# A change to a kernel

A Trainium2 kernel in Tile for eight cores. Each change is traced through the code before it is run; then its result is given, and at the end why.

## The inputs

From the reference program:

~~~python
D_MODEL = 1024
BATCH = 1
SEQ = 512
DEPTH = 2
CHUNK = 64
Q_BLOCK = 128
NORM_EPS = 1e-6
ROPE_THETA = 500000.0
A_HEADS = 8
A_KV_HEADS = 2
A_HEAD_DIM = 64
IDX_HEADS = 4
IDX_DIM = 64
TOPK_MAX = 256
ROT_DIM = A_HEAD_DIM // 4
B_HEADS = 8
B_HEAD_DIM = 64
B_LEFT_CHUNKS = 8
B_MAX_REL = 128
C_HEADS = 4
C_HEAD_DIM = 128
C_CONV = 4
A_WIDTH = A_HEADS * A_HEAD_DIM
A_KV_WIDTH = A_KV_HEADS * A_HEAD_DIM
B_WIDTH = B_HEADS * B_HEAD_DIM
C_WIDTH = C_HEADS * C_HEAD_DIM
BRANCH_WIDTH = 512
N_BRANCH = 3
IN_SPLITS = (A_WIDTH, A_KV_WIDTH, A_KV_WIDTH, IDX_HEADS * IDX_DIM, IDX_DIM, IDX_HEADS, A_WIDTH,
             B_WIDTH, B_WIDTH, B_WIDTH, B_WIDTH,
             C_WIDTH, C_WIDTH, C_WIDTH, C_HEADS, C_HEADS, C_WIDTH, C_WIDTH,
             N_BRANCH * D_MODEL)
IN_WIDTH = sum(IN_SPLITS)
kernel_name = 'hybrid_dsa_chunkattn_mlstm_block'
_drawn_inputs = setup_float32
def setup_float32(seed: int = 0) -> dict:
    key = jax.random.key(0)
    ks = jax.random.split(key, 13)
    f32 = jnp.float32
    x = jax.random.normal(ks[0], (BATCH, SEQ, D_MODEL), f32)
    norm_g = 1.0 + 0.01 * jax.random.normal(ks[1], (DEPTH, D_MODEL), f32)
    w_in = jax.random.normal(ks[2], (DEPTH, D_MODEL, IN_WIDTH), f32) * D_MODEL ** -0.5
    b_in = 0.01 * jax.random.normal(ks[3], (DEPTH, IN_WIDTH), f32)
    f_bias = jax.random.uniform(ks[4], (DEPTH, C_HEADS), f32, 3.0, 6.0)
    conv_w = jax.random.normal(ks[5], (DEPTH, C_CONV, 2 * C_WIDTH), f32) * C_CONV ** -0.5
    conv_b = 0.01 * jax.random.normal(ks[6], (DEPTH, 2 * C_WIDTH), f32)
    rel_bias = 0.1 * jax.random.normal(ks[7], (DEPTH, B_HEADS, 2 * B_MAX_REL + 1), f32)
    c_norm_w = 1.0 + 0.01 * jax.random.normal(ks[8], (DEPTH, C_WIDTH), f32)
    w_branch = jax.random.normal(ks[9], (DEPTH, N_BRANCH, BRANCH_WIDTH, D_MODEL), f32) * BRANCH_WIDTH ** -0.5
    w_out = jax.random.normal(ks[10], (DEPTH, D_MODEL, D_MODEL), f32) * D_MODEL ** -0.5
    final_g = 1.0 + 0.01 * jax.random.normal(ks[11], (D_MODEL,), f32)
    return {'x': x, 'norm_g': norm_g, 'w_in': w_in, 'b_in': b_in, 'f_bias': f_bias, 'conv_w': conv_w,
            'conv_b': conv_b, 'rel_bias': rel_bias, 'c_norm_w': c_norm_w, 'w_branch': w_branch,
            'w_out': w_out, 'final_g': final_g}
def setup_float32(seed=0):
    import zlib
    import numpy as np
    out = dict(_drawn_inputs(seed))
    spreads = {}
    factors = {'norm_g': 4.762, 'conv_b': 8.0, 'rel_bias': 8.0, 'c_norm_w': 8.0, 'final_g': 5.656}
    for name, (base, spread) in spreads.items():
        noise = np.random.default_rng([zlib.crc32(name.encode()), seed]).standard_normal(out[name].shape)
        drawn = base * np.exp(spread * noise) if base else spread * noise
        out[name] = __import__('jax').numpy.asarray(drawn.astype(out[name].dtype))
    for name, factor in factors.items():
        out[name] = (out[name] * factor).astype(out[name].dtype)
    return out
def setup_inputs():
    return {k: jnp.asarray(v).astype(jnp.bfloat16) for k, v in setup_float32(0).items()}
~~~

## The kernel

This version passes the check below. Parts that the changes do not touch are left out, as marked.

~~~python
import numpy as np
from concourse import mybir
import concourse.bass as bass
from concourse.kernels.custom_comms.mesh import tile_mesh_allgather_device, tile_mesh_alltoall_device
G8 = [list(range(8))]
ALL = ("core_a", "core_b", "hbm")
BF = mybir.dt.bfloat16
F16 = mybir.dt.float16
F32 = mybir.dt.float32
ALU = mybir.AluOpType
ACT = mybir.ActivationFunctionType
AX = mybir.AxisListType
EPS = 1e-6
NEG = -1e30
# ... lines 15 to 21 left out
def _consts():
    half = 8
    inv = 1.0 / (500000.0 ** (np.arange(half, dtype=np.float32) * np.float32(2.0) / np.float32(16)))
    ang = np.arange(512, dtype=np.float32)[:, None] * inv[None, :].astype(np.float32)
    cos, sin = np.cos(ang).T.astype(np.float32), np.sin(ang).T.astype(np.float32)
    ch = np.ones((64, 512), np.float32)
    sh = np.zeros((64, 512), np.float32)
    ch[0:8] = cos; ch[8:16] = cos
    sh[0:8] = sin; sh[8:16] = sin
    cosq = np.concatenate([ch, np.ones((64, 512), np.float32)], 0)
    sinq = np.concatenate([sh, np.zeros((64, 512), np.float32)], 0)
    rot = np.zeros((128, 128), np.float32)
    for o in (0, 64):
        for i in range(8):
            rot[o + i + 8, o + i] = -1.0
            rot[o + i, o + i + 8] = 1.0
    ident = np.eye(128, dtype=np.float32)
    antid = ident[::-1].copy()
    k = np.arange(128)
    upper = (k[:, None] <= k[None, :]).astype(np.float32)
    ones = np.ones((128, 128), np.float32)
    pair = ((k[:, None] % 64) == (k[None, :] % 64)).astype(np.float32)
    packed = np.concatenate([cosq, sinq, pair, ident, antid, upper, ones, rot], 1)
    ci = np.stack([np.concatenate([ch, ch], 0)[:, 64 * c:64 * c + 64] for c in range(8)])
    si = np.stack([np.concatenate([sh, sh], 0)[:, 64 * c:64 * c + 64] for c in range(8)])
    own = np.concatenate([ci, si], 2)
    bm = np.zeros((2, 128, 4, 256), np.float32)
    for hf in range(2):
# ... lines 50 to 56 stand in the diff
    import ml_dtypes
    b16 = ml_dtypes.bfloat16
    return packed, own, bm.reshape(2, 128, 1024).astype(b16), adm.astype(b16)
def kernel(tc, ins, outs):
    nc = tc.nc
    out = outs[0]
    packed, own, bmv, admv = _consts()
    c_packed = nc.inline_tensor(packed, name="cpacked")
    c_own = nc.inline_tensor(own, name="cown")
    c_bm = nc.inline_tensor(bmv, name="cbm")
    c_adm = nc.inline_tensor(admv, name="cadm")
    pid = nc.partition_id()
    kvh = pid // 4
    hc = pid // 2
    half = pid % 2
    V, S, P, T = nc.vector, nc.scalar, nc.gpsimd, nc.tensor
    with tc.sbuf_pool(name="cst", bufs=1) as cp, tc.sbuf_pool(name="wt", bufs=2) as wp, \
            tc.sbuf_pool(name="wb", bufs=1) as wbp, tc.sbuf_pool(name="wk", bufs=1) as sp, \
            tc.sbuf_pool(name="wk2", bufs=2) as sp2, tc.psum_pool(name="ps", bufs=8) as pp:
        def bank(dtype=F32, shape=(128, 512)):
            return pp.tile(list(shape), dtype, name="ps", tag="ps")
        BRW = 1948
        SP = mybir.EngineType.SP
        xb = sp.tile([128, 512], BF, name="xb", tag="xbob")
        nc.sync.dma_start(out=xb[0:64, :], in_=ins["x"][0, :, 0:512])
        nc.scalar.dma_start(out=xb[64:128, :], in_=ins["x"][0, :, 512:1024])
        GN0 = wp.tile([128, 512], BF, name="GN")
# ... lines 84 to 87 left out
        PK = cp.tile([128, 512], F32, name="PK")
        PKE = cp.tile([128, 256], F32, name="PKE")
        nc.sync.dma_start(out=PKE[:], in_=c_packed[:, 1024:1280])
        nc.scalar.dma_start(out=PK[:], in_=c_packed[:, 1280:1792])
        PAIR, ID32 = [PKE[:, 128 * i:128 + 128 * i] for i in range(2)]
        ANT, UPP, ONE32, ROT = [PK[:, 128 * i:128 + 128 * i] for i in range(4)]
        ONEB = cp.tile([128, 128], BF, name="ONEB")
        V.memset(ONEB[:], 1.0)
        MH = cp.tile([128, 1], F32, name="MH")
        V.memset(MH[:], -0.5)
        ZER = cp.tile([128, 1], F32, name="ZER")
        V.memset(ZER[:], 0.0)
        BR = cp.tile([128, BRW], BF, name="BR")
        P.memset(BR[:], 0.0)
        YCS = cp.tile([128, 8, 64], F16, name="YCS")
        P.memset(YCS[:], 0.0)
        ISH = cp.tile([64, 2, 128], BF, name="ISH")
        P.memset(ISH[:], 0.0)
        OWN = cp.tile([128, 128], F32, name="OWN")
        ADM = cp.tile([64, 512], BF, name="ADM")
        CS = cp.tile([16, 1024], F32, name="CS")
        COSQ, SINQ = CS[:, 0:512], CS[:, 512:1024]
        BM = cp.tile([128, 1024], BF, name="BM")
# ... lines 111 to 116 stand in the diff
            D = nc.sync.dma_start
            D(out=ADM[:], in_=c_adm[bass.ds(pid, 1), :, :].rearrange("o p f -> (o p) f"))
            D(out=BM[:], in_=c_bm[bass.ds(half, 1), :, :].rearrange("o p f -> (o p) f"))
            P.tensor_copy(out=ID16[:], in_=ID32)
            P.tensor_copy(out=ANTB[:], in_=ANT)
            for a in range(2):
                P.tensor_copy(out=ISH[:, a, 64 * a:64 * a + 64], in_=ID32[0:64, 0:64])
        def gate(dst, src):
            S.copy(out=dst, in_=src)
        def load_a(l, W):
            w = ins["w_in"][l]
            b = ins["b_in"][l]
            D = nc.sync.dma_start
            if l:
                W["GN"] = wp.tile([128, 512], BF, name="GN")
                load_gn(W["GN"], ins["norm_g"][l], nc.sync)
            else:
                W["GN"] = GN0
            WI = wp.tile([128, 8, 388], BF, name="WI", bufs=1)
# ... lines 136 to 141 left out
            WQ = wp.tile([128, 8, 384], BF, name="WQ", bufs=1)
            WV = wp.tile([128, 8, 258], BF, name="WV", bufs=1)
            WC = wp.tile([128, 8, 512], BF, name="WC", bufs=1)
            WG = wp.tile([128, 8, 384], BF, name="WG", bufs=1)
            FB = wp.tile([128, 1], BF, name="FB")
            CV = wp.tile([128, 12], BF, name="CV")
            RB = wp.tile([1, 257], BF, name="RB")
            CN = wp.tile([128, 128], BF, name="CN")
            W.update(WI=WI, WQ=WQ, WV=WV, WC=WC, WG=WG, FB=FB, CV=CV, RB=RB, CN=CN)
# ... lines 151 to 194 left out
        def load_tail(l, W):
            D = nc.sync.dma_start
            WAB = wbp.tile([128, 8, 1024], BF, name="WAB")
            WCB = wbp.tile([128, 4, 1024], BF, name="WCB")
# ... lines 199 to 213 left out
        def rstd_of(x):
# ... lines 215 to 217 left out
            ps = bank()
            T.matmul(ps[:, 0:1], PAIR, ss[:], start=True, stop=True)
            ms = sp2.tile([128, 1], F32, name="ms")
            V.tensor_scalar(out=ms[:], in0=ps[:, 0:1], scalar1=1.0 / 1024, scalar2=EPS, op0=ALU.mult, op1=ALU.add)
            rs = sp2.tile([128, 1], F32, name="rs")
            P.tensor_tensor(out=rs[:], in0=ms[:], in1=MH[:], op=ALU.pow)
            return rs
        def norm_T(x, GN, hl_n):
            rs = rstd_of(x)
            h = sp.tile([128, 512], F32, name="h32", tag="TA")
            V.scalar_tensor_tensor(out=h[:], in0=x, scalar=rs[:], in1=GN[:], op0=ALU.mult, op1=ALU.mult)
            ps = bank()
            for b in range(4):
                T.transpose(ps[:, 128 * b:128 * b + 128], h[:, 128 * b:128 * b + 128], ID32)
            hown = sp.tile([128, 4, 2, 128], F16, name="hown")
            psv = ps[:].rearrange("p (b f) -> p b f", b=4)
            S.copy(out=hown[:, :, 0, :], in_=psv)
            V.tensor_tensor(out=hown[:, :, 1, :], in0=psv, in1=hown[:, :, 0, :], op=ALU.subtract)
            hT = [sp.tile([128, 8, 2, 128], F16, name=f"hT{b}") for b in range(4)]
            dst = [t[:] if hl_n == 2 else t[:, :, 0, :] for t in hT]
            src = [hown[:, b] if hl_n == 2 else hown[:, b, 0] for b in range(4)]
            pat = "R p h f -> S p R h f" if hl_n == 2 else "R p f -> S p R f"
            with tc.collective(replica_groups=G8, shared_outs=dst, sems=4, stream="h") as cc:
                inc = [cc.remote_dma_broadcast_einops(dst[b], src[b], remote_sem=cc.sems[b], repeat=pat) for b in range(4)]
                for b in range(4):
                    cc.wait_inc(cc.sems[b], inc[b], acquire=[dst[b]])
            return hown, hT
        cur = []
        def stage(n):
            if cur:
                cur.pop().__exit__(None, None, None)
            if n:
                c = nc.named_scope(n)
                c.__enter__()
                cur.append(c)
        def layer(l, W, Wn, x_cur, rest, tail):
            NHL = 2 if l == 0 else 1
# ... lines 255 to 261 stand in the diff
                return hT[b][:, R:R + n, hl, 64 * e:64 * e + 64] if n > 1 else hT[b][:, R, hl, 64 * e:64 * e + 64]
            stage("idx")
            psi = bank()
            for g in (2, 0, 1):
                for i, (b, e, hl) in enumerate(KO):
                    T.matmul(psi[:, 64 * g:64 * g + 64], W["WI"][:, 4 * e + b, 128 * g:128 * g + 128],
                             hown[:, b, hl, 64 * e:64 * e + 64], start=i == 0, stop=False)
                T.matmul(psi[:, 64 * g:64 * g + 64], BR[:, 1176 + 128 * g:1304 + 128 * g], ONEB[:, 0:64], start=False, stop=True)
            for i, (b, e, hl) in enumerate(KO):
                T.matmul(psi[0:64, 192:196], hown[:, b, hl, 64 * e:64 * e + 64], W["WI"][:, 4 * e + b, 384:388],
                         start=i == 0, stop=False)
            T.matmul(psi[0:64, 192:196], ONEB[:, 0:64], BR[:, 1560:1564], start=False, stop=True)
            xi = sp.tile([128, 3, 64], F32, name="xi")
            S.copy(out=xi[:], in_=psi[:, 0:192].rearrange("p (g t) -> p g t", g=3))
            iw = sp.tile([64, 4], F32, name="iw")
            S.mul(out=iw[:], in_=psi[0:64, 192:196], mul=1.0 / 16)
            psr = bank()
            T.matmul(psr[:, 0:192], ROT, xi[:].rearrange("p g t -> p (g t)"), start=True, stop=True)
            xr = sp.tile([128, 3, 64], F32, name="xr")
            xs = sp.tile([128, 3, 64], F32, name="xs")
            V.tensor_tensor(out=xr[:], in0=xi[:], in1=COSI.unsqueeze(1).to_broadcast([128, 3, 64]), op=ALU.mult)
            V.tensor_tensor(out=xs[:], in0=psr[:, 0:192].rearrange("p (g t) -> p g t", g=3),
                            in1=SINI.unsqueeze(1).to_broadcast([128, 3, 64]), op=ALU.mult)
            V.tensor_tensor(out=xr[:], in0=xr[:], in1=xs[:], op=ALU.add)
            ikT = sp.tile([128, 8, 64], F32, name="ikT")
            tile_mesh_allgather_device(tc, ikT[:], xr[:, 2, :], "R p f -> S p R f", replica_groups=G8, stream="k")
            if l == 0:
                gate(W["WV"][0:1, 0, 0:1], hT[0][0:1, 0, 0, 0:1])
                rest(0)
                gate(W["WC"][0:1, 0, 0:1], ikT[0:1, 0, 0:1])
                rest(1)
            else:
                gate(W["WCB"][0:1, 0, 0:1], ikT[0:1, 0, 0:1])
                for i in range(5):
                    tail(i)
            stage("colb")
            psb = bank()
# ... lines 299 to 306 left out
            BV = sp2.tile([128, 16], F32, name="BV")
            BVH = sp2.tile([128, 16], F32, name="BVH")
# ... lines 309 to 313 left out
            x32s, qk = [], [None, None]
# ... lines 315 to 335 left out
            VT = sp.tile([128, 4, 260], F16, name="VT")
            P.memset(VT[:, :, 256:257], 1.0)
            IF = sp.tile([128, 4, 2], F32, name="IF")
            def vproj(j):
# ... lines 340 to 346 left out
                S.copy(out=VT[:, j, 0:256], in_=ps[:, 0:256])
                S.copy(out=IF[:, j, :], in_=ps[:, 256:258])
            sc = sp.tile([64, 512], F32, name="sc")
            def score(h):
                stage("score")
                o = 64 * (h % 2)
                psl = bank()
                T.matmul(psl[0:64, :], xr[o:o + 64, h // 2, :], ikT[o:o + 64].rearrange("p r t -> p (r t)"), start=True, stop=True)
                if h == 0:
                    V.tensor_scalar(out=sc[:], in0=psl[0:64, :], scalar1=0.0, scalar2=iw[:, 0:1], op0=ALU.max, op1=ALU.mult)
                    V.tensor_tensor(out=sc[:], in0=sc[:], in1=ADM[:], op=ALU.add)
                else:
                    rl = sp2.tile([128, 512], F32, name="rl", tag="th")
                    S.activation(out=rl[0:64], in_=psl[0:64, :], func=ACT.Relu)
                    V.scalar_tensor_tensor(out=sc[:], in0=rl[0:64], scalar=iw[:, h:h + 1], in1=sc[:], op0=ALU.mult, op1=ALU.add)
            MK = sp.tile([64, 8, 512], BF, name="MK", tag="MK")
            def topk():
                wk_ = sp.tile([64, 512], F32, name="wk_")
                for r in range(16):
                    stage("topk")
                    m8 = sp2.tile([64, 8], F32, name="m8")
                    src = sc if r == 0 else wk_
                    V.max(out=m8[:], in_=src[:])
                    V.match_replace(out=wk_[:], in_to_replace=m8[:], in_values=src[:], imm_value=-3e38)
                    if r < 15:
                        yield
                stage("topk")
                msk = sp.tile([64, 512], BF, name="msk")
                V.tensor_scalar(out=wk_[:], in0=wk_[:], scalar1=-2e38, scalar2=NEG, op0=ALU.is_gt, op1=ALU.mult)
                V.tensor_tensor(out=msk[:], in0=wk_[:], in1=ADM[:], op=ALU.min)
                tile_mesh_allgather_device(tc, MK[:], msk[:], "R p f -> S p R f", replica_groups=G8, stream="m")
                yield
            tkg = topk()
            def tk(n):
                for _ in range(n):
                    next(tkg, None)
            def need(k1, k2):
# ... lines 384 to 412 stand in the diff
            ps = proj(W["WQ"], 128)
# ... lines 414 to 419 stand in the diff
            vproj(1)
            stage("qkp")
            qk_rope(1)
            vproj(2)
            vproj(3)
            need(9, 4)
            x16s = []
            def c_evac(g, ps):
                x16 = sp.tile([128, 515], F16, name=f"cx{g}")
                P.memset(x16[:, 0:3], 0.0)
                S.activation(out=x16[:, 3:515], in_=ps[:], func=ACT.Identity, bias=BC[:, 3 + g:4 + g])
                if g == 0:
                    xo = sp.tile([128, 259], F16, name="cxo")
                    P.tensor_copy(out=xo[:], in_=x16[:, bass.ds(half * 256, 259)])
                    x16 = xo
                x16s.append(x16)
            cqk = []
            def c_conv(g):
                stage("cconv")
                x16, N = x16s[g], (256, 512)[g]
                ps2 = bank()
                for kk in range(4):
                    T.matmul(ps2[:, 0:N], dgs[4 * g + kk][:], x16[:, kk:kk + N], start=kk == 0, stop=kk == 3)
                th = sp2.tile([128, 512], F32, name="th")
                S.activation(out=th[:, 0:N], in_=ps2[:, 0:N], func=ACT.Tanh, scale=0.5, bias=BVH[:, g:g + 1])
                y5 = sp2.tile([128, 512], F32, name="y5")
                S.activation(out=y5[:, 0:N], in_=ps2[:, 0:N], func=ACT.Identity, bias=BVH[:, 2 + g:3 + g],
                             scale=0.5 * (128 ** -0.5 if g == 0 else 1.0))
                r16 = sp.tile([128, 512], F16, name=f"cr{g}")
                P.tensor_tensor(out=th[:, 0:N], in0=th[:, 0:N], in1=y5[:, 0:N], op=ALU.mult)
                P.tensor_tensor(out=r16[:, 0:N], in0=th[:, 0:N], in1=y5[:, 0:N], op=ALU.add)
                cqk.append(r16)
            stage("cproj")
            ps = proj(W["WC"], 0)
            stage("cstat")
            fg = sp.tile([128, 4], F32, name="fg")
            V.tensor_scalar(out=fg[:], in0=IF[:, :, 1], scalar1=FBC[:, 0:1], scalar2=None, op0=ALU.add)
# ... lines 457 to 466 left out
            ps = proj(W["WC"], 128)
            c_evac(1, ps)
            stage("cstat")
            lf = sp.tile([128, 4], F32, name="lf")
            V.scalar_tensor_tensor(out=lf[:], in0=fg[:], scalar=0.0, in1=fa[:], op0=ALU.min, op1=ALU.subtract)
            lx = sp.tile([128, 4], F32, name="lx")
            V.memset(lx[:, 0:1], 0.0)
            V.tensor_tensor_scan(out=lx[:, 1:4], data0=ZER[:].to_broadcast([128, 3]), data1=lf[:, 0:3], initial=0.0, op0=ALU.add, op1=ALU.add)
            need(2, 3)
            c_conv(0)
            stage("cstat")
            psF = bank()
            T.matmul(psF[:, 0:4], UPP, lf[:], start=True, stop=False)
            T.matmul(psF[:, 0:4], ONE32, lx[:], start=False, stop=True)
            FC = sp.tile([128, 4], F32, name="FC")
            V.tensor_copy(out=FC[:], in_=psF[:, 0:4])
            GC = sp.tile([128, 4], F32, name="GC")
            V.tensor_tensor(out=GC[:], in0=IF[:, :, 0], in1=FC[:], op=ALU.subtract)
            DG = sp.tile([128, 4, 128], F32, name="DG", tag="TD")
            P.tensor_tensor(out=DG[:], in0=ID32.unsqueeze(1).to_broadcast([128, 4, 128]),
                            in1=GC[:].unsqueeze(2).to_broadcast([128, 4, 128]), op=ALU.mult)
            OG = sp.tile([128, 2, 128], F32, name="OG", tag="OG")
            ZG = sp.tile([128, 2, 128], F32, name="ZG")
            def oz(i2):
                stage("coz")
                ps = bank()
                for i, (b, e, hl) in enumerate(KT):
                    for a in range(2):
                        T.matmul(ps[64 * a:64 * a + 64, 0:256], hH[:, b, 2 * i2 + a, hl, 64 * e:64 * e + 64], W["WC"][:, 4 * e + b, 256:512], start=i == 0, stop=False)
                for a in range(2):
                    T.matmul(ps[64 * a:64 * a + 64, 0:256], ONEB[:, 0:64], BR[:, 920:1176], start=False, stop=True)
                th = sp2.tile([128, 256], F32, name="tho")
                S.activation(out=th[:], in_=ps[:, 0:256], func=ACT.Tanh, scale=0.5)
                S.copy(out=ZG[:, i2, :], in_=ps[:, 128:256])
                P.tensor_scalar(out=th[:], in0=th[:], scalar1=1.0, scalar2=0.5, op0=ALU.add, op1=ALU.mult)
                P.tensor_copy(out=OG[:, i2, :], in_=th[:, 0:128])
# ... lines 503 to 509 stand in the diff
            SZ = sp.tile([128, 512], F32, name="SZ")
            thz = sp2.tile([128, 512], F32, name="th")
            S.activation(out=thz[:], in_=psz[:], func=ACT.Tanh, scale=0.5, bias=BCH[:, 2:3])
            z5 = sp2.tile([128, 512], F32, name="y5")
# ... lines 514 to 537 stand in the diff
                V.scalar_tensor_tensor(out=jk[:], in0=MO[:, 128 * i:128 * i + 128], scalar=1.0, in1=ID32,
                                       op0=ALU.mult, op1=ALU.mult, accum_out=FL[:, i:i + 1])
            V.tensor_tensor(out=FL[:], in0=FL[:], in1=FO[:], op=ALU.add)
            V.tensor_scalar(out=FL[:], in0=FL[:], scalar1=-1.0, scalar2=80.0, op0=ALU.mult, op1=ALU.min)
            S.activation(out=FL[:], in_=FL[:], func=ACT.Exp)
            GDT = F32 if l == 0 else F16
            GS = sp.tile([128, 8, 192], GDT, name="GS")
            GR = sp.tile([128, 8, 192], GDT, name="GR")
            def gates():
                for s2 in range(4):
                    ps = bank()
                    for ss_ in range(2):
                        stage("gates")
                        R = 2 * s2 + ss_
                        for i, (b, e, hl) in enumerate(KT):
                            for dh in range(2):
                                T.matmul(ps[64 * dh:64 * dh + 64, 192 * ss_:192 * ss_ + 192], lhs_chunk(R, b, e, hl), W["WG"][:, 4 * e + b, 192 * dh:192 * dh + 192], start=i == 0, stop=False)
                        for dh in range(2):
                            T.matmul(ps[64 * dh:64 * dh + 64, 192 * ss_:192 * ss_ + 192], ONEB[:, 0:64], BR[:, 1564 + 192 * dh:1756 + 192 * dh], start=False, stop=True)
                        if ss_ == 1:
                            S.activation(out=GS[:, 2 * s2:2 * s2 + 2, :].rearrange("p s f -> p (s f)"), in_=ps[:, 0:384], func=ACT.Tanh, scale=0.5)
                            if s2 == 3:
                                tile_mesh_alltoall_device(tc, GR[:], GS[:], replica_groups=G8, stream="g")
                        yield
            gg = gates()
            def gt(n=1):
                for _ in range(n):
                    next(gg, None)
            gt(4)
            stage("catt")
            PC = sp.tile([128, 4, 256], F16, name="PC")
            for jj in range(2):
                ps = bank()
                for a in range(2):
                    j = 2 * jj + a
                    T.matmul(ps[:, 256 * a:256 * a + 256], cqk[1][:, 128 * j:128 * j + 128], cqk[0][:, 0:256], start=True, stop=True)
                V.tensor_tensor(out=PC[:, 2 * jj:2 * jj + 2, :], in0=ps[:].rearrange("p (a f) -> p a f", a=2),
                                in1=EW[:, 2 * jj:2 * jj + 2, :], op=ALU.mult)
# ... lines 576 to 729 stand in the diff
                    T.transpose(psM[:, 128 * b:128 * b + 128], mg[:, 128 * b:128 * b + 128], ID32)
            mT = sp.tile([128, 4, NHL, 128], F16, name="mT", tag="MB")
            psMv = psM[:].rearrange("p (b f) -> p b f", b=4)
            S.mul(out=mT[:, :, 0, :], in_=psMv, mul=0.5)
            if NHL == 2:
                V.scalar_tensor_tensor(out=mT[:, :, 1, :], in0=psMv, scalar=0.5, in1=mT[:, :, 0, :], op0=ALU.mult, op1=ALU.subtract)
            psX = bank()
            for hl in range(NHL):
                for b in range(4):
                    for dh in range(2):
                        for eh in range(2):
                            T.matmul(psX[64 * eh:64 * eh + 64, :], mT[:, b, hl, 64 * dh:64 * dh + 64],
                                     W["WO"][:, 4 * dh + b, 512 * eh:512 * eh + 512],
                                     start=hl == 0 and b == 0 and dh == 0, stop=hl == NHL - 1 and b == 3 and dh == 1)
# ... lines 744 to 749 stand in the diff
            tail0 = load_tail(0, Ws[0])
            x1 = layer(0, Ws[0], Ws[1], x_cur, rest, tail0)
            tail1 = load_tail(1, Ws[1])
            x2 = layer(1, Ws[1], None, x1, None, tail1)
            GF = sp.tile([128, 512], BF, name="GF", tag="OG")
            stage(None)
            load_gn(GF, ins["final_g"], nc.sync)
            rs = rstd_of(x2[:])
            ob = sp.tile([128, 512], BF, name="ob", tag="xbob")
            V.scalar_tensor_tensor(out=ob[:], in0=x2[:], scalar=rs[:], in1=GF[:], op0=ALU.mult, op1=ALU.mult)
            EV = sp.tile([128, 8, 512], BF, name="EV", tag="hH")
            tile_mesh_allgather_device(tc, EV[:], ob[:], "R p f -> S p R f", replica_groups=G8, stream="o")
            for e in range(2):
                nc.sync.dma_start(out=out[0].rearrange("(r t) c -> t r c", t=64)[:, :, 512 * e:512 * e + 512], in_=EV[64 * e:64 * e + 64])
        x_cur = cp.tile([128, 512], F32, name="x0", tag="xc", bufs=2)
        V.tensor_copy(out=x_cur[:], in_=xb[:])
        with tc.manual_schedule(engines={SP, mybir.EngineType.PE, mybir.EngineType.DVE, mybir.EngineType.Activation}):
            body([{}, {}], x_cur)
~~~

## The check

Each version is built for the chip and then run in the instruction-level simulator with its race detector on. The run must end, and the outputs must be finite and agree with the reference within bounds. A version can fail by a data race, a semaphore race, a deadlock, NaN or inf, wrong values, a read of memory that it has not written, or a refusal by the build. The simulator fills memory that was never written with NaN and refuses most reads of bytes that still belong to an earlier tile. Tile gives a tile its slot at its first write; tiles of one tag take their slots in the order in which the code first writes them, while other ready work may be reordered; a deadlock over slots is found when the kernel is built.

## Change 1, to the kernel above

~~~diff
--- before.py
+++ after.py
@@ -50,7 +50,7 @@
         for j in range(4):
             s = 128 * j + k[:, None]
             l = 256 * hf + np.arange(256)[None, :]
-            bm[hf, :, j, :] = np.where(s <= l, 0.0, 1e4)
+            bm[hf, :, j, :] = np.where(s <= l, 0.0, 1e9)
     adm = np.zeros((8, 64, 512), np.float32)
     for c in range(8):
         adm[c, :, 64 * (c + 1):] = NEG
@@ -111,6 +111,8 @@
         COSI, SINI = OWN[:, 0:64], OWN[:, 64:128]
         nc.scalar.dma_start(out=OWN[:], in_=c_own[bass.ds(pid, 1), :, :].rearrange("o p f -> (o p) f"))
         nc.scalar.dma_start(out=CS[:], in_=c_packed[0:16, 0:1024])
+        BT = cp.tile([128, 512], BF, name="BT")
+        P.memset(BT[64:128, 448:512], NEG)
         ID16 = cp.tile([128, 128], F16, name="ID16")
         ANTB = cp.tile([128, 128], BF, name="ANTB")
         def late_consts():
@@ -255,7 +257,7 @@
             stage("norm")
             hown, hT = norm_T(x_cur[:], W["GN"], NHL)
             KT = [(b, e, hl) for b in range(4) for e in range(2) for hl in range(NHL)]
-            KO = [(b, e, hl) for b in range(4) for e in range(2) for hl in range(2)]
+            KO = [(b, e, hl) for hl in range(2) for b in range(4) for e in range(2)]
             def rhs_all(b, e, hl):
                 return hT[b][:, :, hl, 64 * e:64 * e + 64]
             def lhs_chunk(R, b, e, hl, n=1):
@@ -384,29 +386,32 @@
                 tk(k1 if l == 0 else k2)
             def strip():
                 ER = wp.tile([1, 640], BF, name="ER", bufs=1)
-                P.memset(ER[:], 0.0)
                 RB = W["RB"]
-                P.tensor_copy(out=ER[:, 0:384], in_=RB[:, 256:257].to_broadcast([1, 384]))
+                S.copy(out=ER[:, 0:384], in_=RB[:, 256:257].to_broadcast([1, 384]))
                 rb_rev = bass.AP(RB[:].tensor, RB[:, 255:256].offset, [list(RB[:].ap[0]), [-1, 255]])
-                P.tensor_copy(out=ER[:, 384:639], in_=rb_rev)
+                S.copy(out=ER[:, 384:639], in_=rb_rev)
                 scr = nc.dram_tensor(f"bscr{l}", [1, 640], BF)
-                nc.sync.dma_start(out=scr[:, :], in_=ER[:])
-                BT = wp.tile([128, 512], BF, name="BT", bufs=1)
-                nc.sync.dma_start(out=BT[:], in_=bass.AP(scr, 0, [[1, 128], [1, 512]]))
-                P.memset(BT[64:128, 448:512], NEG)
-                W["BT"] = BT
-            P.tensor_copy(out=BV[:, 0:10], in_=W["CV"][:, 0:10])
-            for g in range(2):
-                P.tensor_scalar(out=BVH[:, g:g + 1], in0=BV[:, 8 + g:9 + g], scalar1=0.5, scalar2=None, op0=ALU.mult)
-                P.tensor_scalar(out=BVH[:, 2 + g:3 + g], in0=BV[:, 8 + g:9 + g], scalar1=0.5 * (128 ** -0.5 if g == 0 else 1.0), scalar2=None, op0=ALU.mult)
+                nc.sync.dma_start(out=scr[:, 0:639], in_=ER[:, 0:639])
+                nc.sync.dma_start(out=BT[0:64, :], in_=bass.AP(scr, 0, [[1, 64], [1, 512]]))
+                nc.sync.dma_start(out=BT[64:128, 0:448], in_=bass.AP(scr, 64, [[1, 64], [1, 448]]))
             dgs = []
-            for g in range(2):
-                for kk in range(4):
-                    dg = sp.tile([128, 128], F16, name=f"dg{g}{kk}")
-                    P.tensor_scalar(out=dg[:], in0=ID16[:], scalar1=BV[:, 4 * g + kk:4 * g + kk + 1], scalar2=None, op0=ALU.mult)
-                    dgs.append(dg)
             FBC = sp2.tile([128, 1], F32, name="FBC")
-            P.tensor_copy(out=FBC[:], in_=W["FB"][:])
+            def conv_consts():
+                S.copy(out=BV[:, 0:10], in_=W["CV"][:, 0:10])
+                S.mul(out=BVH[:, 0:2], in_=BV[:, 8:10], mul=0.5)
+                S.mul(out=BVH[:, 2:3], in_=BV[:, 8:9], mul=0.5 * 128 ** -0.5)
+                S.mul(out=BVH[:, 3:4], in_=BV[:, 9:10], mul=0.5)
+                S.copy(out=FBC[:], in_=W["FB"][:])
+                for g in range(2):
+                    for kk in range(4):
+                        dg = sp.tile([128, 128], F16, name=f"dg{g}{kk}")
+                        S.activation(out=dg[:], in_=ID16[:], func=ACT.Copy, scale=BV[:, 4 * g + kk:4 * g + kk + 1])
+                        dgs.append(dg)
+            def warm(n):
+                stage("warm")
+                psw = bank()
+                for _ in range(n):
+                    T.matmul(psw[:], ONEB[:], WARM, start=True, stop=True)
             stage("qkp")
             qk_evac(0, proj(W["WQ"], 0))
             stage("qkp")
@@ -414,6 +419,7 @@
             qk_evac(1, ps)
             for h in range(4):
                 score(h)
+            conv_consts()
             vproj(0)
             stage("qkp")
             qk_rope(0)
@@ -503,7 +509,24 @@
                 P.tensor_tensor(out=ZG[:, i2, :], in0=ZG[:, i2, :], in1=th[:, 128:256], op=ALU.mult)
                 P.tensor_tensor(out=ZG[:, i2, :], in0=ZG[:, i2, :], in1=W["CN"][:], op=ALU.mult)
             oz(0)
+            stage("cstat")
+            psG = bank()
+            T.matmul(psG[:], ONE32, DG[:].rearrange("p j f -> p (j f)"), start=True, stop=True)
             c_conv(1)
+            need(16, 3)
+            stage("cstat")
+            MB = sp.tile([128, 512], F32, name="MB", tag="MB")
+            V.tensor_tensor_scan(out=MB[:], data0=ZER[:].to_broadcast([128, 512]), data1=psG[:], initial=0.0, op0=ALU.add, op1=ALU.max)
+            MO = sp.tile([128, 256], F32, name="MO", tag="MO")
+            P.tensor_copy(out=MO[:], in_=MB[:, bass.ds(half * 256, 256)])
+            FO = sp.tile([128, 2], F32, name="FO")
+            P.tensor_copy(out=FO[:], in_=FC[:, bass.ds(half * 2, 2)])
+            EW = sp.tile([128, 4, 256], F32, name="EW")
+            for j in range(4):
+                P.tensor_scalar(out=EW[:, j, :], in0=MO[:], scalar1=GC[:, j:j + 1], scalar2=None, op0=ALU.subtract)
+            for jj in range(2):
+                P.tensor_tensor(out=EW[:, 2 * jj:2 * jj + 2, :], in0=EW[:, 2 * jj:2 * jj + 2, :],
+                                in1=BM[:, 512 * jj:512 * jj + 512].rearrange("p (a f) -> p a f", a=2), op=ALU.add)
             oz(1)
             stage("zg")
             psz = proj(W["WQ"], 256)
@@ -514,24 +537,12 @@
             S.activation(out=z5[:], in_=psz[:], func=ACT.Identity, scale=0.5, bias=BCH[:, 2:3])
             P.tensor_tensor(out=thz[:], in0=thz[:], in1=z5[:], op=ALU.mult)
             P.tensor_tensor(out=SZ[:], in0=thz[:], in1=z5[:], op=ALU.add)
+            strip()
             stage("cstat")
-            psG = bank()
-            T.matmul(psG[:], ONE32, DG[:].rearrange("p j f -> p (j f)"), start=True, stop=True)
-            strip()
+            for jj in range(2):
+                S.activation(out=EW[:, 2 * jj:2 * jj + 2], in_=EW[:, 2 * jj:2 * jj + 2], func=ACT.Exp, scale=-1.0)
             tk(16)
             stage("cstat")
-            MB = sp.tile([128, 512], F32, name="MB", tag="MB")
-            V.tensor_tensor_scan(out=MB[:], data0=ZER[:].to_broadcast([128, 512]), data1=psG[:], initial=0.0, op0=ALU.add, op1=ALU.max)
-            MO = sp.tile([128, 256], F32, name="MO")
-            V.tensor_copy(out=MO[:], in_=MB[:, bass.ds(half * 256, 256)])
-            EW = sp.tile([128, 4, 256], F32, name="EW")
-            for j in range(4):
-                V.scalar_tensor_tensor(out=EW[:, j, :], in0=MO[:], scalar=GC[:, j:j + 1],
-                                       in1=BM[:, 256 * j:256 * j + 256], op0=ALU.subtract, op1=ALU.max)
-            for jj in range(2):
-                S.activation(out=EW[:, 2 * jj:2 * jj + 2], in_=EW[:, 2 * jj:2 * jj + 2], func=ACT.Exp, scale=-1.0)
-            FO = sp.tile([128, 2], F32, name="FO")
-            V.tensor_copy(out=FO[:], in_=FC[:, bass.ds(half * 2, 2)])
             FL = sp.tile([128, 2], F32, name="FL")
             for i in range(2):
                 jk = sp2.tile([128, 128], F32, name="jk", tag="hh")
@@ -576,154 +587,143 @@
             ABs = [sp.tile([128, 8, 64], F16, name="AB")] * 2
             ABR = [sp.tile([128, 8, 64], F16, name="ABR")] * 2
             combos = [(0, 0), (0, 1), (1, 0)] if NHL == 2 else [(0, 0)]
-            def attn(br):
-                name = "attB" if br else "attA"
+            qhl, khl = qk
+            psO = []
+            prs = {}
+            def Sx(br, i):
+                stage("att")
                 o = 64 * br
-                qhl, khl = qk
-                psO = bank()
-                prs = {}
-                def Sx(i):
-                    stage(name)
-                    Wd = 128 * (i + 1)
-                    ps = bank()
-                    if br == 1:
-                        T.matmul(ps[:, 0:Wd], ANTB[:], W["BT"][:, 512 - Wd:512], start=True, stop=False)
-                    else:
-                        for a in range(2):
-                            T.matmul(ps[:, 0:Wd], ISH[:, a, :], MK[:, 2 * i + a, 0:Wd], start=a == 0, stop=False)
-                    for ci_, (x, y) in enumerate(combos):
-                        T.matmul(ps[:, 0:Wd], qhl[x][o:o + 64, 128 * i:128 * i + 128], khl[y][o:o + 64, 0:Wd],
-                                 start=False, stop=ci_ == len(combos) - 1)
-                    nm = sp2.tile([128, 1], F32, name="nm")
-                    V.tensor_reduce(out=nm[:], in_=ps[:, 0:Wd], axis=AX.X, op=ALU.max, negate=True)
-                    pr = sp2.tile([128, 512], F16, name="pr")
-                    sm = sp2.tile([128, 1], F32, name="sm")
-                    S.activation(out=pr[:, 0:Wd], in_=ps[:, 0:Wd], func=ACT.Exp, bias=nm[:], accum_out=sm[:])
-                    prs[i] = (pr, sm)
-                def Tx(i):
-                    stage(name)
-                    Wd = 128 * (i + 1)
-                    pr, sm = prs[i]
-                    V.reciprocal(out=sm[:], in_=sm[:])
-                    V.tensor_scalar(out=pr[:, 0:Wd], in0=pr[:, 0:Wd], scalar1=sm[:], scalar2=None, op0=ALU.mult)
-                    psP = bank(F16, (128, 512))
-                    for j in range(i + 1):
-                        T.transpose(psP[:, 128 * j:128 * j + 128], pr[:, 128 * j:128 * j + 128], ID16[:])
-                    pT = sp2.tile([128, 512], F16, name="pT")
-                    S.copy(out=pT[:, 0:Wd], in_=psP[:, 0:Wd])
-                    prs[i] = pT
-                def PV(i):
-                    stage(name)
-                    pT = prs[i]
-                    for j in range(i + 1):
-                        T.matmul(psO[o:o + 64, 128 * i:128 * i + 128], VT[:, j, o:o + 64], pT[:, 128 * j:128 * j + 128],
-                                 start=j == 0, stop=j == i)
-                Sx(3); Sx(2); yield
-                Sx(1); Tx(3); yield
-                Sx(0); Tx(2); PV(3); yield
-                Tx(1); PV(2); yield
-                Tx(0); PV(1); yield
-                PV(0)
-                V.tensor_tensor(out=ABs[br][o:o + 64].rearrange("p s t -> p (s t)"), in0=psO[o:o + 64, :], in1=SZ[o:o + 64, :], op=ALU.mult)
-                tile_mesh_alltoall_device(tc, ABR[br][o:o + 64], ABs[br][o:o + 64], replica_groups=G8, stream=name)
+                Wd = 128 * (i + 1)
+                ps = bank()
+                if br == 1:
+                    T.matmul(ps[:, 0:Wd], ANTB[:], BT[:, 512 - Wd:512], start=True, stop=False)
+                else:
+                    for a in range(2):
+                        T.matmul(ps[:, 0:Wd], ISH[:, a, :], MK[:, 2 * i + a, 0:Wd], start=a == 0, stop=False)
+                for ci_, (x, y) in enumerate(combos):
+                    T.matmul(ps[:, 0:Wd], qhl[x][o:o + 64, 128 * i:128 * i + 128], khl[y][o:o + 64, 0:Wd],
+                             start=False, stop=ci_ == len(combos) - 1)
+                nm = sp2.tile([128, 1], F32, name="nm", bufs=4)
+                V.tensor_reduce(out=nm[:], in_=ps[:, 0:Wd], axis=AX.X, op=ALU.max, negate=True)
+                pr = sp2.tile([128, 512], F16, name="pr", bufs=3)
+                sm = sp2.tile([128, 1], F32, name="sm", bufs=4)
+                S.activation(out=pr[:, 0:Wd], in_=ps[:, 0:Wd], func=ACT.Exp, bias=nm[:], accum_out=sm[:])
+                prs[br, i] = (pr, sm)
+            def Tx(br, i):
+                stage("att")
+                Wd = 128 * (i + 1)
+                pr, sm = prs[br, i]
+                V.reciprocal(out=sm[:], in_=sm[:])
+                V.tensor_scalar(out=pr[:, 0:Wd], in0=pr[:, 0:Wd], scalar1=sm[:], scalar2=None, op0=ALU.mult)
+                psP = bank(F16, (128, 512))
+                for j in range(i + 1):
+                    T.transpose(psP[:, 128 * j:128 * j + 128], pr[:, 128 * j:128 * j + 128], ID16[:])
+                pT = sp2.tile([128, 512], F16, name="pT")
+                S.copy(out=pT[:, 0:Wd], in_=psP[:, 0:Wd])
+                prs[br, i] = pT
+            def PV(br, i):
+                stage("att")
+                o = 64 * br
+                pT = prs[br, i]
+                for j in range(i + 1):
+                    T.matmul(psO[0][o:o + 64, 128 * i:128 * i + 128], VT[:, j, o:o + 64], pT[:, 128 * j:128 * j + 128],
+                             start=j == 0, stop=j == i)
+            tiles = [(1, 3), (1, 2), (0, 3), (1, 1), (0, 2), (1, 0), (0, 1), (0, 0)]
+            YC = sp.tile([128, 4, 64], F16, name="YC")
+            YCR = sp.tile([128, 8, 64], F16, name="YCR")
+            def ctail():
+                stage("catt")
+                psT = bank()
+                psN = bank()
+                psNv = psN[:].rearrange("p (i f) -> p i f", i=2)
+                for i2 in range(2):
+                    for j in range(4):
+                        T.matmul(psN[:, 256 * i2:256 * i2 + 129], PC[:, j, 128 * i2:128 * i2 + 128], VT[:, j, 128:257], start=j == 0, stop=j == 3)
+                dn = sp2.tile([128, 2], F32, name="dn")
+                S.activation(out=dn[:], in_=psNv[:, :, 128], func=ACT.Abs)
+                V.tensor_tensor(out=dn[:], in0=dn[:], in1=FL[:], op=ALU.max)
+                V.reciprocal(out=dn[:], in_=dn[:])
+                hh = sp.tile([128, 2, 128], F32, name="hhc", tag="MO")
+                mv = sp2.tile([128, 2, 2], F32, name="mv")
+                st = sp2.tile([128, 2, 6], F32, name="st")
+                for i2 in range(2):
+                    V.scalar_tensor_tensor(out=hh[:, i2], in0=psNv[:, i2, 0:128], scalar=dn[:, i2:i2 + 1], in1=OG[:, i2, :], op0=ALU.mult, op1=ALU.mult)
+                for i2 in range(2):
+                    V.bn_stats(out=st[:, i2], in_=hh[:, i2])
+                for i2 in range(2):
+                    V.bn_aggr(out=mv[:, i2], in_=st[:, i2])
+                rr = sp2.tile([128, 2], F32, name="rr")
+                V.tensor_scalar(out=rr[:], in0=mv[:, :, 1], scalar1=EPS, scalar2=None, op0=ALU.add)
+                P.tensor_tensor(out=rr[:], in0=rr[:], in1=MH[:].to_broadcast([128, 2]), op=ALU.pow)
                 yield
-            gB = attn(1)
-            next(gB)
-            stage("catt")
-            psT = bank()
-            psN = bank()
-            psNv = psN[:].rearrange("p (i f) -> p i f", i=2)
-            for i2 in range(2):
-                for j in range(4):
-                    T.matmul(psN[:, 256 * i2:256 * i2 + 129], PC[:, j, 128 * i2:128 * i2 + 128], VT[:, j, 128:257], start=j == 0, stop=j == 3)
-            dn = sp2.tile([128, 2], F32, name="dn")
-            S.activation(out=dn[:], in_=psNv[:, :, 128], func=ACT.Abs)
-            V.tensor_tensor(out=dn[:], in0=dn[:], in1=FL[:], op=ALU.max)
-            V.reciprocal(out=dn[:], in_=dn[:])
-            hh = sp.tile([128, 2, 128], F32, name="hhc")
-            mv = sp2.tile([128, 2, 2], F32, name="mv")
-            st = sp2.tile([128, 2, 6], F32, name="st")
-            for i2 in range(2):
-                V.scalar_tensor_tensor(out=hh[:, i2], in0=psNv[:, i2, 0:128], scalar=dn[:, i2:i2 + 1], in1=OG[:, i2, :], op0=ALU.mult, op1=ALU.mult)
-            for i2 in range(2):
-                V.bn_stats(out=st[:, i2], in_=hh[:, i2])
-            for i2 in range(2):
-                V.bn_aggr(out=mv[:, i2], in_=st[:, i2])
-            rr = sp2.tile([128, 2], F32, name="rr")
-            V.tensor_scalar(out=rr[:], in0=mv[:, :, 1], scalar1=EPS, scalar2=None, op0=ALU.add)
-            P.tensor_tensor(out=rr[:], in0=rr[:], in1=MH[:].to_broadcast([128, 2]), op=ALU.pow)
+                stage("catt")
+                for i2 in range(2):
+                    V.tensor_scalar(out=hh[:, i2], in0=hh[:, i2], scalar1=mv[:, i2, 0:1], scalar2=rr[:, i2:i2 + 1], op0=ALU.subtract, op1=ALU.mult)
+                P.tensor_tensor(out=hh[:], in0=hh[:], in1=ZG[:], op=ALU.mult)
+                yield
+                yield
+                stage("catt")
+                for i2 in range(2):
+                    T.transpose(psT[:, 128 * i2:128 * i2 + 128], hh[:, i2], ID32)
+                V.tensor_copy(out=YCS[:, bass.ds(half * 4, 4), :], in_=psT[:, 0:256].rearrange("p (s t) -> p s t", s=4))
+                tile_mesh_alltoall_device(tc, YCR[:], YCS[:], replica_groups=G8, stream="c")
+                ycv = YCR[:].rearrange("p (h two) t -> p h two t", two=2)
+                P.tensor_tensor(out=YC[:], in0=ycv[:, :, 0, :], in1=ycv[:, :, 1, :], op=ALU.add)
+                yield
+            ct = ctail()
+            psO.append(bank())
+            Sx(*tiles[0])
+            next(ct, None)
+            Sx(*tiles[1])
             gt(1)
-            next(gB)
-            stage("catt")
-            for i2 in range(2):
-                V.tensor_scalar(out=hh[:, i2], in0=hh[:, i2], scalar1=mv[:, i2, 0:1], scalar2=rr[:, i2:i2 + 1], op0=ALU.subtract, op1=ALU.mult)
-            P.tensor_tensor(out=hh[:], in0=hh[:], in1=ZG[:], op=ALU.mult)
-            gt(1)
-            next(gB)
-            stage("catt")
-            for i2 in range(2):
-                T.transpose(psT[:, 128 * i2:128 * i2 + 128], hh[:, i2], ID32)
-            V.tensor_copy(out=YCS[:, bass.ds(half * 4, 4), :], in_=psT[:, 0:256].rearrange("p (s t) -> p s t", s=4))
-            YCR = sp.tile([128, 8, 64], F16, name="YCR")
-            tile_mesh_alltoall_device(tc, YCR[:], YCS[:], replica_groups=G8, stream="c")
-            YC = sp.tile([128, 4, 64], F16, name="YC")
-            ycv = YCR[:].rearrange("p (h two) t -> p h two t", two=2)
-            P.tensor_tensor(out=YC[:], in0=ycv[:, :, 0, :], in1=ycv[:, :, 1, :], op=ALU.add)
-            gt(1)
-            next(gB)
-            gt(1)
-            next(gB)
-            gt(2)
-            next(gB)
+            for k in range(8):
+                if k + 2 < 8:
+                    Sx(*tiles[k + 2])
+                Tx(*tiles[k])
+                if k:
+                    PV(*tiles[k - 1])
+                if k < 4:
+                    next(ct, None)
+                gt(1)
+            PV(*tiles[7])
             gt(8)
+            V.tensor_tensor(out=ABs[0][:].rearrange("p s t -> p (s t)"), in0=psO[0][:], in1=SZ[:], op=ALU.mult)
+            tile_mesh_alltoall_device(tc, ABR[0][:], ABs[0][:], replica_groups=G8, stream="ab")
+            stage("post")
             if l == 0:
                 for i in range(5):
                     tail(i)
                 rest_n = load_a(1, Wn)
                 rest_n(0)
                 rest_n(1)
-            psA, psB, psC = None, None, None
             gv = GR[:].rearrange("p r (n j) -> p n r j", n=3)
-            psM = [None]
-            def br_mm(n):
-                stage("post")
-                psn = bank()
-                if n == 2:
-                    for h in range(4):
-                        for dh in range(2):
-                            T.matmul(psn[64 * dh:64 * dh + 64, :], YC[:, h, :], W["WCB"][:, h, 512 * dh:512 * dh + 512], start=h == 0, stop=h == 3)
-                else:
-                    for R in range(8):
-                        for dh in range(2):
-                            T.matmul(psn[64 * dh:64 * dh + 64, :], ABR[n][64 * n:64 * n + 64, R, :],
-                                     W["WAB"][64 * n:64 * n + 64, R, 512 * dh:512 * dh + 512], start=R == 0, stop=R == 7)
-                return psn
             tmp = {}
             def br_mul(n, psn):
                 stage("post")
-                t = sp.tile([128, 512], F32, name=f"mt{n}", tag=("th", "TC", "TD")[n]) if n else sp2.tile([128, 512], F32, name="mt0", tag="th")
+                t = sp.tile([128, 512], F32, name=f"mt{n}", tag=("TA", "TC", "TD")[n])
                 V.scalar_tensor_tensor(out=t[:].rearrange("p (r j) -> p r j", r=8), in0=gv[:, n], scalar=1.0,
                                        in1=psn[:].rearrange("p (r j) -> p r j", r=8), op0=ALU.add, op1=ALU.mult)
                 tmp[n] = t
-            psC = br_mm(2)
-            psB = br_mm(1)
-            gA = attn(0)
-            next(gA)
+            stage("post")
+            psC, psB, psA = bank(), bank(), bank()
+            for h in range(4):
+                for dh in range(2):
+                    T.matmul(psC[64 * dh:64 * dh + 64, :], YC[:, h, :], W["WCB"][:, h, 512 * dh:512 * dh + 512], start=h == 0, stop=h == 3)
             br_mul(2, psC)
+            warm(4)
+            stage("post")
+            for R in range(8):
+                for n, psn in ((0, psA), (1, psB)):
+                    for dh in range(2):
+                        T.matmul(psn[64 * dh:64 * dh + 64, :], ABR[0][64 * n:64 * n + 64, R, :],
+                                 W["WAB"][64 * n:64 * n + 64, R, 512 * dh:512 * dh + 512], start=R == 0, stop=R == 7)
+            br_mul(0, psA)
+            t12 = sp.tile([128, 512], F32, name="t12", tag="TB")
+            P.tensor_tensor(out=t12[:], in0=tmp[0][:], in1=tmp[2][:], op=ALU.add)
             br_mul(1, psB)
-            next(gA)
-            next(gA)
-            next(gA)
-            stage("post")
-            t12 = sp.tile([128, 512], F32, name="t12", tag="TA")
-            P.tensor_tensor(out=t12[:], in0=tmp[1][:], in1=tmp[2][:], op=ALU.add)
-            next(gA)
-            next(gA)
-            stage("post")
-            psA = br_mm(0)
-            br_mul(0, psA)
+            tmp[0] = tmp[1]
             psM = bank()
-            mg = sp.tile([128, 512], F32, name="mg", tag="TB")
+            mg = sp.tile([128, 512], F32, name="mg", tag="TA")
             for q in range(2):
                 V.tensor_tensor(out=mg[:, 256 * q:256 * q + 256], in0=tmp[0][:, 256 * q:256 * q + 256], in1=t12[:, 256 * q:256 * q + 256], op=ALU.add)
                 for b in (2 * q, 2 * q + 1):
@@ -744,6 +744,7 @@
             xn = cp.tile([128, 512], F32, name=f"x{l + 1}", tag="xc", bufs=2)
             V.tensor_tensor(out=xn[:], in0=psX[:], in1=x_cur[:], op=ALU.add)
             return xn
+        WARM = BM[:, 0:512]
         def body(Ws, x_cur):
             rest = load_a(0, Ws[0])
             late_consts()
~~~

### Trace

1. The hunks in order.
   - The `bm` fill goes from 1e4 to 1e9.
   - `BT` [128,512] BF moves to pool `cp`, with one corner memset at [64:128, 448:512].
   - `KO` puts `hl` outermost.
   - `strip()` copies on `S`, drops the `ER` memset and loads `BT` with two DMAs. `conv_consts()` moves `BV`, `BVH`, `FBC` and `dgs` to `S`. `warm()` is new.
   - `conv_consts()` is called after the scores.
   - `psG`, `MB`, `MO` (tag `MO`), `FO` and `EW` move earlier; `MO`, `FO` and `EW` go to `P`.
   - The two `attn` generators become one eight-tile pipeline with one `psO`, one `ab` all-to-all and `ctail`. `hh` takes tag `MO`; tags TA, TB, TC and TD are reassigned.
   - `WARM = BM[:, 0:512]`.

2. Mask. Before, `EW` was max(MO - GC, BM); now it is (MO - GC) + BM. For s <= l, BM is 0, and MO is a running max that includes GC at s, so the difference is already nonnegative and the lost max does nothing. For s > l the sum is about 1e9, and `Exp` with `scale=-1.0` gives 0. Could GC be large enough to cancel 1e9? GC is an input gate minus a sum of log-sigmoids over 512 steps, far smaller. The values agree.

3. `KO`. The same 16 triples are visited. `start=i == 0` now falls on (0,0,0), as before, and each of the four groups in `psi` finishes before the next `start`. Clearing bits in the bank therefore hits only finished columns, whose data stays (the PSUM page of the Trainium skill says only bits are cleared).

4. `strip`. `ER` columns 0:384 and 384:639 are written, and column 639 is not. Is 639 read? The DMA sends `scr[:, 0:639]` from `ER[:, 0:639]`. The first `BT` load reaches 63 + 511 = 574 in `scr`; the second starts at 64 and reaches 64 + 63 + 447 = 574. Row 64 + p at column c holds element 64 + p + c, as the old [1,128] pattern gave. The corner 448:512 of rows 64:128 has only the memset, and neither DMA covers it, so layer 1 still finds NEG. The layer 1 DMAs over `BT` overwrite layer 0's data only after its `ANTB` matmuls, which are tracked accesses of one tile.

5. `conv_consts`. `BV`, `BVH` and `FBC` are filled after `score(h)`. First printed readers: `c_conv(0)` reads `dgs[0..3]` and `BVH`, and `fg` reads `FBC`; both come later in the code. `dgs` receives 8 tiles in order 4*g+kk, matching `dgs[4 * g + kk]`. `BVH` column 2 gets 0.5 * 128**-0.5 and column 3 gets 0.5, as before. `ACT.Copy` takes an F32 [128,1] `scale`, which the ScalarE page allows as a per-partition pointer. Lines 315 to 335 are left out; nothing printed shows `BV` read there.

6. Operands moved to `P`. `MB`, `FC`, `MO`, `GC`, `EW` and `BM` are all SBUF; PSUM `psG` is read only by `V.tensor_tensor_scan`. The dynamic slice on `P` has the same form as `cxo`. F32 with BF inputs on `P` already appears as `ZG` times `CN`. `FO` is written before `FL` adds it. `psG` now spans `c_conv(1)` and the `need(16, 3)` steps; beside it only one `ps2` is live, well under 8 banks.

7. Attention order. tiles[0..7] = B3, B2, A3, B1, A2, B0, A1, A0. Before the loop: Sx0, Sx1. Trip k=0: Sx2, Tx0. k=1: Sx3, Tx1, PV0. k=5: Sx7, Tx5, PV4. k=7: Tx7, PV6, then PV7.
   - `pr` has 3 slots. Sx3 needs Tx0's transposes, which stand earlier on PE.
   - `pT` has 2 slots. Tx2 needs PV0 done; PV0 is in trip 1.
   - `sm` and `nm` have 4 slots with at most three pending.
   None of these waits points forward in code.

8. Does sharing `psO` break accumulation? Branch A writes partitions 0:64, branch B 64:128; each PV runs start to stop without another PV between. A later `start` clears bits over the bank in its own two quadrants, where the other column ranges are already complete. All eight (br, i) blocks are written before the V multiply, so 128 x 512 is covered.

9. `ctail` and gates. `ct` call 1 writes `psN` and the stats; k=0 scales `hh`; k=1 does nothing; k=2 transposes and issues stream `c`; k=3 finishes. Gates: 4 + 1 + three trips = 8, so stream `g` is sent at k=2. Live banks there: `psO`, `psT`, one gates bank, and a current `ps` or `psP`: at most about five or six. `hh` takes the slot of `MO` (both 1024 bytes) after the `EW` and `FL` reads, all earlier. No cycle forms over slots.

10. Collective `ab` carries all 128 partitions of `AB` once per layer. Matching rows 64n:64n+64 of `ABR[0]` meet rows 64n of `WAB`, as the old two half-sends did. The shape equals that of stream `c`, [128,8,64] F16.

11. The output projection interleaves n=0 and n=1, row tiles 0 and 64. The PSUM page warns that different row tiles must not hit one bank together. `psA` and `psB` are separate live tiles, hence separate banks; inside each, `dh` picks different quadrants, so both `start` flags are independent.

12. Tags. mt2 on TD, mt0 on TA, t12 on TB = mt0 + mt2, mt1 on TC, then `tmp[0] = tmp[1]`, and `mg` on TA. Does `mg` overwrite mt0 too early? mt0's last reader is `t12` on `P`, which `mg` must read anyway. The result is mt1 + mt0 + mt2, all three branches once.

13. `warm(4)`. `WARM` is bound before `body` runs. BM was loaded in `late_consts`; the sums stay below 1.3e11, finite, in a bank nobody reads.

14. Space. `pr` adds 1024 bytes and `hhc` no longer has its own 1024; `BT` moves at equal size; `nm` and `sm` add four small slots. Growth is negligible.

15. No fault was met. The riskiest new access is the interleaved `psA`/`psB` accumulation beside the shared `psO`; it is closed by `psC, psB, psA = bank(), bank(), bank()` and by the quadrant split `o:o + 64`. Some doubt remains over the left-out readers of `BV`. The forecast is a pass.

Verdict before the run: it passes the check (chance of passing: 80 in 100).

### Result

The version passed the check.

## Why change 1 passed

A near version read memory that it had not written, or went out of bounds:

~~~text
concourse.bass_interp.WorkerFailure: Worker process crashed during simulation: 1 (exit code 1), 2 (exit code 1), 3 (exit code 1), 4 (exit code 1), 5 (exit code 1), 6 (exit code 1), 7 (exit code 1), 8 (exit code 1)
Worker 1 raised RuntimeError: Attempt to read data for sbuf tensor ER_925 (id: 127) accessed memory that's partially uninitialized
(The other workers' errors are in this exception's `raised`, and on stderr.)
~~~

From that version to this one:

~~~diff
--- before.py
+++ after.py
@@ -392,5 +392,5 @@
                 S.copy(out=ER[:, 384:639], in_=rb_rev)
                 scr = nc.dram_tensor(f"bscr{l}", [1, 640], BF)
-                nc.sync.dma_start(out=scr[:, :], in_=ER[:])
+                nc.sync.dma_start(out=scr[:, 0:639], in_=ER[:, 0:639])
                 nc.sync.dma_start(out=BT[0:64, :], in_=bass.AP(scr, 0, [[1, 64], [1, 512]]))
                 nc.sync.dma_start(out=BT[64:128, 0:448], in_=bass.AP(scr, 64, [[1, 64], [1, 448]]))
~~~

The place most easily broken is `strip()`. The change drops `P.memset(ER[:], 0.0)`, so `ER`, declared `[1, 640]`, is filled only by the copies to `ER[:, 0:384]` and `ER[:, 384:639]`. Those write 384 + 255 = 639 elements, and element 639 has no writer.

The passing version sends `scr[:, 0:639]` from `ER[:, 0:639]`, which is exactly the written range. The near version kept `out=scr[:, :], in_=ER[:]`, which reads all 640. Its message names `ER_925` as "partially uninitialized", matching that one element. The two versions differ only in this DMA line.

The shorter send leaves `scr` element 639 unwritten in turn. The two `BT` loads do not touch it: the first ends at 63 + 511 = 574, the second at 64 + 63 + 447 = 574. The corner of `BT` that neither load fills has `P.memset(BT[64:128, 448:512], NEG)`.

The deciding rule, that a DMA's read of never-written bytes of an SBUF tile fails in the simulator, comes from the check's statement and the message. In the kernel before the change the full-width memset protected the same full send.

On a chip. No chip run of this version is shown, and a pass in the simulator leaves that open.

The trace in hindsight. The forecast was right. Step 4 decided it: it found column 639 unwritten, matched the 0:639 send and bounded both loads at 574. Step 9's count that `hh` and `MO` are both 1024 bytes holds: 2 x 128 x 4 and 256 x 4 are both 1024. Step 14's "`pr` adds 1024 bytes" also recounts correctly, one more slot of 512 F16. Step 1 is false in one detail: `mt1` and `mt2` keep the tags TC and TD, and only TA and TB change hands among the tiles of the merge. Step 11 misnames the matmuls with `WAB`: they are the branch projection, and the output projection is the later one with `WO`. Neither slip touches the outcome. Step 5 left lines 315 to 335 open as possible `BV` readers; the pass settles that for the simulator. Step 6's "well under 8 banks" does not need the left-out `proj`: the scan that reads `psG` stands before `proj(W["WQ"], 256)` in the code.

To carry over. When a memset that covered a whole tile is removed, add up the ranges the remaining writers fill and compare them with every later read, including a DMA that sends the whole tile.
